# A change to a kernel

A Trainium2 kernel in Tile. Each change is traced through the code before it is run; then its result is given, and at the end why.

## The inputs

From the reference program:

~~~python
D_MODEL = 2048
BATCH = 1
SEQ = 128
DEPTH = 1
DEC_BATCH = 1
DEC_SEQ = 512
PAST_LEN = 256
GRID_W = 64
N_HEADS_A = 8
HEAD_K = 128
HEAD_V = 128
WIDTH_A = N_HEADS_A * HEAD_V
N_GROUPS_B = 8
GROUP_C = 128
WIDTH_B = N_GROUPS_B * GROUP_C
MIX_WIDTH = WIDTH_A + WIDTH_B
SGU_CHUNK = 128
DELTA_CHUNK = 64
SHORT_CONV = 5
FFN_CONV = 3
D_FF = 5632
N_MOD = 6
EPS = 1e-6
QK_WIDTH = N_HEADS_A * HEAD_K
QKV_WIDTH = 2 * QK_WIDTH + WIDTH_A
IN_OFFSETS = (QKV_WIDTH, QKV_WIDTH + WIDTH_A, QKV_WIDTH + WIDTH_A + 2 * N_HEADS_A,
              QKV_WIDTH + WIDTH_A + 4 * N_HEADS_A, QKV_WIDTH + WIDTH_A + 4 * N_HEADS_A + WIDTH_B)
P_IN = QKV_WIDTH + WIDTH_A + 4 * N_HEADS_A + 2 * WIDTH_B
kernel_name = "hybrid_gdn_gmlp_flow_step"
_first_inputs = setup_inputs
_narrow_inputs = setup_inputs
~~~

The reference program's inputs, by name, type and shape:

~~~text
x_prompt: float32 [1, 128, 2048]
x_sample: float32 [1, 512, 2048]
state_fwd: float32 [1, 1, 8, 128, 128]
state_bwd: float32 [1, 1, 8, 128, 128]
c: float32 [1, 2048]
c_ctx: float32 [2048]
w_ada: float32 [1, 2048, 12288]
b_ada: float32 [1, 12288]
norm1_w: float32 [1, 2048]
w_in: float32 [1, 2048, 6176]
conv_a_w: float32 [1, 1, 5, 3072]
a_log: float32 [1, 2, 8]
dt_bias: float32 [1, 2, 8]
gdn_norm_w: float32 [1, 128]
sgu_norm_w: float32 [1, 1024]
sgu_w: float32 [1, 8, 128, 128]
sgu_b: float32 [1, 8, 128]
w_out: float32 [1, 2048, 2048]
norm2_w: float32 [1, 2048]
w_up: float32 [1, 2048, 11264]
ffn_conv_w: float32 [1, 3, 3, 11264]
ffn_conv_b: float32 [1, 11264]
w_down: float32 [1, 5632, 2048]
final_norm_w: float32 [2048]
~~~

## The kernel

This version passes the check below. Parts that the changes do not touch are left out, as marked.

~~~python
from contextlib import ExitStack
import concourse.bass as bass
import concourse.tile as tile
from concourse import mybir
from concourse._compat import with_exitstack
F32 = mybir.dt.float32
F32R = mybir.dt.float32r
AF = mybir.ActivationFunctionType
ALU = mybir.AluOpType
PSUM = bass.MemoryType.PSUM
DRAM = bass.MemoryType.DRAM
D = 2048
KD = 16
TL, TC = 512, 128
T = TL + TC
HALF = 320
H = 8
NF = 44
EPS = 1e-6
CTX_OFF = 516
CONV_LEN = 644
ROWS, GW = 8, 64
NPAR = 5
LOG = False
PACK = (("ident", 128), ("b_ada", 6 * KD), ("n1w", KD), ("n2w", KD), ("fnw", KD), ("dmask", 256), ("a_log", 16),
        ("dt_bias", 16), ("i16", 16), ("rmask", 2), ("lv", 32), ("nl32", 32), ("i32", 32), ("conv_a", 120),
        ("gdn_w", 1), ("sgu_nw", 8))
class Light:
    def __init__(self, gen, deps=(), lat=0.0):
        self.gen, self.deps, self.lat = gen, deps, lat
        self.ready, self.done = None, None
class Weave:
    def __init__(self):
        self.t = 0.0
        self.lights = []
    def add(self, gen, deps=(), lat=0.0):
        x = Light(gen, deps, lat)
        self.lights.append(x)
        return x
    def _ready(self, x):
        if x.ready is None:
            if any(d.done is None for d in x.deps):
                return None
            x.ready = max([self.t if not x.deps else 0.0] + [d.done for d in x.deps]) + x.lat
        return x.ready
    def _advance(self, x):
        try:
            pe, lat = next(x.gen)
            self.t += pe
            x.ready = self.t + lat
        except StopIteration:
            x.done = self.t
            self.lights.remove(x)
    def poll(self):
        again = True
        while again:
            again = False
            for x in self.lights:
                r = self._ready(x)
                if r is not None and r <= self.t:
                    self._advance(x)
                    again = True
                    break
    def heavy(self, cost):
        self.t += cost
        self.poll()
    def finish(self, *xs):
        t0 = self.t
        while any(x.done is None for x in xs):
            rs = [(self._ready(x), n) for n, x in enumerate(self.lights)]
            r, n = min((r, n) for r, n in rs if r is not None)
            self.t = max(self.t, r)
            self._advance(self.lights[n])
        if LOG and self.t > t0 + 0.5:
            print(f"forced: {t0:.1f} -> {self.t:.1f}")
class Mark:
    def __init__(self, done=None):
        self.done = done
@with_exitstack
def hybrid_step_kernel(ctx: ExitStack, tc: tile.TileContext, i, o):
    nc = tc.nc
    V, S, G, PE, SY = nc.vector, nc.scalar, nc.gpsimd, nc.tensor, nc.sync
    ctx.enter_context(tc.manual_schedule())
    const = ctx.enter_context(tc.tile_pool(name="const", bufs=1))
    actp = ctx.enter_context(tc.tile_pool(name="act", bufs=16))
    wp = ctx.enter_context(tc.tile_pool(name="w", bufs=3))
    dram = ctx.enter_context(tc.tile_pool(name="dram", bufs=1, space=DRAM))
    psA = ctx.enter_context(tc.tile_pool(name="psA", bufs=2, space=PSUM))
    ps1 = ExitStack()
    psG = ps1.enter_context(tc.tile_pool(name="psG", bufs=3, space=PSUM))
    psB = ps1.enter_context(tc.tile_pool(name="psB", bufs=1, space=PSUM))
    wv = Weave()
    def gbank():
        return psG.tile([128, 512], F32, tag="g", name="g")
    def cload(name, shape):
        t = const.tile(shape, F32, name=name)
        SY.dma_start(out=t, in_=i[name])
        return t
    reqs = []
    def want(src, n):
        reqs.append((src, n))
    KP = 512
    for e in range(8):
        want(i["w_sv0"][e], KP)
        if e >= 3:
            want(i["w_h"][e - 3, 0], KP)
    for j in range(NPAR):
        want(i["w_h"][j, 1], KP)
    for m in range(NPAR, 32):
        for hf in range(2):
            want(i["w_h"][m, hf], KP)
    for ci in range(2):
        for pc in range(8):
            want(i["w_sv12"][ci, pc], 272)
    for nm, n in (("w_u", 8), ("w_out", KD)):
        for m in range(n):
            for hf in range(2):
                want(i[nm][m, hf], KP)
    for g in range(NF // 4):
        for n in range(4):
            for m in (2 * (4 * g + n), 2 * (4 * g + n) + 1):
                for hf in range(2):
                    want(i["w_up"][m, hf], KP)
            if n == 0 and g:
                for dp in range(8):
# ... lines 126 to 130 left out
    def load_to(r):
        while nxt["raw"] <= min(r, len(reqs) - 1):
            src, n = reqs[nxt["raw"]]
            raw = wp.tile([128, 1024], F32, tag="wraw", name="wraw")
            SY.dma_start(out=raw[:, :2 * n], in_=src)
            raws[nxt["raw"]] = raw
            nxt["raw"] += 1
    def conv_to(p):
        while nxt["conv"] <= min(p, 2 * len(reqs) - 1):
# ... lines 140 to 143 left out
            hi = wp.tile([128, KP], F32R, tag="whi", name="whi", bufs=4)
            lo = wp.tile([128, KP], F32R, tag="wlo", name="wlo", bufs=4)
# ... lines 146 to 150 left out
            nxt["conv"] += 1
    def piece():
        p = nxt["use"]
        nxt["use"] += 1
        conv_to(p + 2)
        load_to(p // 2 + 2)
        return pieces.pop(p)
    def new_act(k):
        return (actp.tile([128, T + 2], F32R, tag="ahi", name=f"ahi{k}"),
                actp.tile([128, T + 2], F32R, tag="alo", name=f"alo{k}"))
    def split(src, k):
        hi, lo = new_act(k)
        S.activation(out=hi[:, :T], in_=src, func=AF.Copy)
        V.tensor_tensor(out=lo[:, :T], in0=src, in1=hi[:, :T].bitcast(F32), op=ALU.subtract)
        return hi, lo
    def mm3(outs, wh, wl, xs, first, last, ext=0):
        for n, (a, b) in enumerate(((wl, xs[0]), (wh, xs[1]), (wh, xs[0]))):
            for hh in range(2):
                c = slice(hh * HALF, (hh + 1) * HALF + hh * ext)
                PE.matmul(out=outs[hh], lhsT=a, rhs=b[:, c], start=first and n == 0, stop=last and n == 2)
    def kprod(outs, acts, k0, k1, first, last, ext=0):
        for k in range(k0, k1):
            if k % 4 == 0:
                hi, lo = piece()
            c = slice(k % 4 * 128, (k % 4 + 1) * 128)
            mm3(outs, hi[:, c], lo[:, c], acts[k], first and k == k0, last and k == k1 - 1, ext)
            yield 0.82
    def pa_tile():
        pt = psA.tile([128, 2, 512], F32, tag="pA", name="pA")
        return pt, [pt[:, 0, :HALF], pt[:, 1, :HALF]]
    def proj(acts, k0=0, k1=KD, after=None):
        pt, outs = pa_tile()
        for k, c in enumerate(kprod(outs, acts, k0, k1, True, True), k0):
            wv.heavy(c)
            if after is not None:
                after(k)
        return pt
    c_pad = cload("c_pad", [128, KD, 32])
    S.activation(out=c_pad, in_=c_pad, func=AF.Silu)
    mods = const.tile([128, 6, KD, 2], F32, name="mods")
    scm = const.tile([128, 2, KD, 2], F32, name="scm")
    CH = [[(0, 2 * e), (0, 2 * e + 1), (1, 2 * e), (1, 2 * e + 1)] for e in range(8)]
# ... lines 193 to 197 left out
    cs = {}
    def ada_load_to(p, pool, last):
        while acur["n"] <= min(p, last):
            n = acur["n"]
            w = pool.tile([128, 2, 512], F32, tag="wada", name="wada")
            SY.dma_start(out=w, in_=i["w_ada"][n // 8, n % 8].rearrange("p (a b) -> p a b", a=2))
            aw[n] = w
            acur["n"] += 1
    def ada_piece(pa, ch, pc):
        w = aw.pop(ch * 8 + pc)
        for a in range(2):
            k = pc * 2 + a
            r = 32 * (k % 4)
            PE.matmul(out=pa[r:r + 32, :], lhsT=c_pad[:, k, :], rhs=w[:, a, :],
                      start=k < 4, stop=k >= 12, skip_group_check=True)
    def ada_finish(pa, ch, pool):
        asb = pool.tile([128, 512], F32, tag="asb", name="asb")
        S.activation(out=asb, in_=pa, func=AF.Copy)
        def rest():
# ... lines 217 to 220 left out
            am = pool.tile([128, 4, 2], F32, tag="am", name="am")
# ... lines 222 to 237 left out
    def ada_light(ch0, ch1, pool, spool, gap):
        for ch in range(ch0, ch1):
            pa = psB.tile([128, 512], F32, tag="pa", name="pa")
            for pc in range(8):
                ada_load_to(ch * 8 + pc + 1, pool, ch1 * 8 - 1)
                ada_piece(pa, ch, pc)
                yield 0.43, gap
            rest = ada_finish(pa, ch, spool)
            yield 0.0, 1.5
            rest()
            yield 0.43, gap
    def bcast_row(cols, get):
        a, b = get(), get()
        for c in range(5):
            PE.matmul(out=a[:, c * 128:(c + 1) * 128] if c < 4 else b[:, :128],
                      lhsT=cols[:, c:c + 1].to_broadcast([128, 128]), rhs=cs["ident"],
                      start=True, stop=True)
        return a, b
    def col_sums(acc, get):
        ps = get()
        for c in range(5):
            PE.matmul(out=ps[:, c:c + 1], lhsT=acc[:, c * 128:(c + 1) * 128], rhs=cs["ones"][:, 0:1],
                      start=True, stop=True)
        return ps
    def rsqrt5(ps, scale, eps, pool):
        r = pool.tile([128, 5], F32, tag="rs", name="rs")
        V.tensor_scalar(out=r, in0=ps[:, 0:5], scalar1=scale, scalar2=eps, op0=ALU.mult, op1=ALU.add)
        r2 = pool.tile([128, 5], F32, tag="rs2", name="rs2")
        G.tensor_tensor(out=r2, in0=r, in1=cs["mhalf"][:, 0:5], op=ALU.pow)
        return r2
    def sumsq(acc, src, first, pool, tag="sq"):
        if first:
            S.activation(out=acc, in_=src, func=AF.Square)
        else:
            sq = pool.tile([128, T], F32, tag=tag, name="sq")
            S.activation(out=sq, in_=src, func=AF.Square)
            V.tensor_tensor(out=acc, in0=acc, in1=sq, op=ALU.add)
    svss = const.tile([128, 5, 3], F32, name="svss")
    def sv_outs(n, get):
        a0, _ = pa_tile()
        a1, _ = pa_tile()
        g = get()
        return [a0[:, 0, :n], a0[:, 1, :n], a1[:, 0, :n], a1[:, 1, :n], g[:, :n]]
    def sv_k(outs, k, acts, wts, n):
        hi, lo = wts
        for t in range(5):
            tk = slice(t * 128, (t + 1) * 128)
            xh, xl = acts[k][0][:, tk], acts[k][1][:, tk]
            PE.matmul(out=outs[t], lhsT=xh, rhs=lo, start=k == 0, stop=False)
            PE.matmul(out=outs[t], lhsT=xh, rhs=hi, start=False, stop=False)
            PE.matmul(out=outs[t], lhsT=xl, rhs=hi, start=False, stop=k == KD - 1)
            yield 3 * n / 2400.0
    def sv_finish(outs, ci, col0, n, skip, get):
        for t in range(5):
            g = get()[:, :n]
            S.activation(out=g, in_=outs[t][:, skip:skip + n], func=AF.Gelu_apprx_tanh)
            G.dma_start(out=svd[:, t, col0:col0 + n], in_=g)
            S.activation(out=outs[t][:, skip:skip + n], in_=g, func=AF.Square, accum_out=svss[:, t, ci:ci + 1])
    mixd = dram.tile([KD, 128, T], F32, name="mixd")
    svd = dram.tile([128, 5, 1024], F32, name="svd")
    gcd = dram.tile([80, 128], F32, name="gcd")
    pard = dram.tile([NPAR, 128, 2, HALF], F32, name="pard")
    lbd = dram.tile([2, 128, 160], F32, name="lbd")
    abr = const.tile([128, 5, 32], F32, name="abr")
    hs = []
    with tc.tile_pool(name="start", bufs=1) as sp, tc.tile_pool(name="start2", bufs=2) as sp2, \
            tc.tile_pool(name="start7", bufs=6) as sp7:
        xs, xq = [], []
        for q in range(4):
            t = sp.tile([128, 4, T], F32, name=f"xq{q}")
            SY.dma_start(out=t, in_=i["xT"][:, q * 4:(q + 1) * 4, :])
            xq.append(t)
        pk = const.tile([128, sum(n for _, n in PACK)], F32, name="pk")
        SY.dma_start(out=pk, in_=i["pk"])
# ... lines 312 to 319 left out
        for nm, v, n in (("ones", 1.0, 128), ("half", 0.5, 8), ("mhalf", -0.5, 8)):
            cs[nm] = const.tile([128, n], F32, name=nm)
            V.memset(cs[nm], v)
        acc = sp.tile([128, T], F32, name="acc")
# ... lines 324 to 327 left out
        pa0 = psB.tile([128, 512], F32, tag="pa", name="pa")
        for pc in range(2):
# ... lines 330 to 333 left out
        bcs = sp.tile([128, T], F32, name="bcs")
        V.tensor_copy(out=bcs[:, :TL], in_=bc[0])
        V.tensor_copy(out=bcs[:, TL:], in_=bc[1][:, :TC])
        for k in range(2):
            V.tensor_tensor(out=xs[k], in0=xs[k], in1=bcs, op=ALU.mult)
        def modulate_k(k):
            x = xs[k]
            if k > 1:
                V.tensor_tensor(out=x, in0=x, in1=bcs, op=ALU.mult)
            for seg, r in ((slice(0, TL), 0), (slice(TL, T), 1)):
                V.tensor_scalar(out=x[:, seg], in0=x[:, seg], scalar1=scm[:, 0, k, r:r + 1],
                                scalar2=mods[:, 0, k, r:r + 1], op0=ALU.mult, op1=ALU.add)
            hs.append(split(x, k))
        pend = []
        outs = None
        def half_tile(j):
            pt, po = pa_half()
            for _ in kprod(po, hs, 0, 8, True, True):
                yield
            par = wp.tile([128, 1024], F32, tag="wraw", name="par")[:, 0:T].rearrange("p (a b) -> p a b", a=2)
            for hh in range(2):
                S.activation(out=par[:, hh, :], in_=pt[hh][:, :HALF], func=AF.Copy)
            G.dma_start(out=pard[j], in_=par)
        def pa_half():
            pt = [gbank(), gbank()]
            return pt, [p[:, :HALF] for p in pt]
        gq = []
        def g0():
            gq.append(0)
            return xq[3].rearrange("p a b -> p (a b)")[:, 480 * len(gq) - 480:480 * len(gq)]
        def sv_stage(e):
            for a in range(2):
                wts = piece()
                for _ in sv_k(outs, 2 * e + a, hs, wts, KP):
                    yield
            if e == 7:
                for t in range(5):
                    V.tensor_copy(out=abr[:, t, :], in_=outs[t][:, 0:32])
                sv_finish(outs, 0, 0, 480, 32, g0)
            if e >= 3:
                yield from half_tile(e - 3)
        def work(n):
            for _ in range(n):
                while pend:
                    if next(pend[0], 1) is None:
                        break
                    pend.pop(0)
        for e in range(8):
            pa = psB.tile([128, 512], F32, tag="pa", name="pa") if e else pa0
# ... lines 383 to 401 left out
    for nm in ("gc", "neg", "es", "egl", "beta"):
        gate[nm] = const.tile([128, 5, 2, H], F32, name=nm)
    dmask = cs["dmask"]
    def gates(gp):
        tri = hp.tile([128, 10, 128], F32, tag="DT", name="tri")[:, 0:4, :]
        G.dma_start(out=tri, in_=i["tri"])
        alog, dtb = cs["a_log"], cs["dt_bias"]
        yield 0.0, 0.0
        a = gp.tile([128, 5, 16], F32, name="a")
        V.tensor_tensor(out=a, in0=abr[:, :, 0:16], in1=dtb.unsqueeze(1).to_broadcast([128, 5, 16]),
                        op=ALU.add)
        e = gp.tile([128, 5, 16], F32, name="e")
        S.activation(out=e, in_=a, func=AF.Abs)
        S.activation(out=e, in_=e, func=AF.Exp, scale=-1.0)
        z = gp.tile([128, 5, 16], F32, name="z")
        V.tensor_scalar(out=z, in0=e, scalar1=2.0, scalar2=None, op0=ALU.add)
        V.reciprocal(out=z, in_=z)
        V.tensor_tensor(out=z, in0=z, in1=e, op=ALU.mult)
        z2 = gp.tile([128, 5, 16], F32, name="z2")
        V.tensor_tensor(out=z2, in0=z, in1=z, op=ALU.mult)
        p = gp.tile([128, 5, 16], F32, name="p")
        V.tensor_scalar(out=p, in0=z2, scalar1=1.0 / 17, scalar2=None, op0=ALU.mult)
        for n in (15, 13, 11, 9, 7, 5, 3):
            V.scalar_tensor_tensor(out=p, in0=p, scalar=1.0 / n, in1=z2, op0=ALU.add, op1=ALU.mult)
        V.scalar_tensor_tensor(out=p, in0=p, scalar=1.0, in1=z, op0=ALU.add, op1=ALU.mult)
        V.tensor_scalar(out=a, in0=a, scalar1=0.0, scalar2=None, op0=ALU.max)
        V.scalar_tensor_tensor(out=a, in0=p, scalar=2.0, in1=a, op0=ALU.mult, op1=ALU.add)
        S.activation(out=alog, in_=alog, func=AF.Exp)
        gl = gp.tile([128, 5, 2, H], F32, name="gl")
        V.scalar_tensor_tensor(out=gl.rearrange("p c d h -> p c (d h)"), in0=a, scalar=-1.0,
                               in1=alog.unsqueeze(1).to_broadcast([128, 5, 16]),
                               op0=ALU.mult, op1=ALU.mult)
        b = gate["beta"].rearrange("p c d h -> p c (d h)")
        S.activation(out=b, in_=abr[:, :, 16:32], func=AF.Exp, scale=-1.0)
        V.tensor_scalar(out=b, in0=b, scalar1=1.0, scalar2=None, op0=ALU.add)
        V.reciprocal(out=b, in_=b)
        yield 0.0, 9.0
        ps = gbank()
        pv = [ps[:, j * 80:(j + 1) * 80].rearrange("p (c d h) -> p c d h", c=5, d=2) for j in range(3)]
        for d in range(2):
            PE.matmul(out=pv[0][:, :, d, :], lhsT=tri[:, d, :], rhs=gl[:, :, d, :], start=True, stop=True)
            PE.matmul(out=pv[1][:, :, d, :], lhsT=tri[:, 2 + d, :], rhs=gl[:, :, d, :], start=True, stop=True)
        PE.matmul(out=pv[2], lhsT=cs["ones"], rhs=gl, start=True, stop=True)
        V.tensor_copy(out=gate["gc"], in_=pv[0])
        ghc = gp.tile([128, H, 5, 2], F32, name="ghc")
        for d in range(2):
            V.tensor_copy(out=ghc[:, :, :, d], in_=gate["gc"][:, :, d, :].rearrange("p c h -> p h c"))
        S.activation(out=gate["neg"], in_=pv[0], func=AF.Exp)
        V.tensor_scalar(out=gate["neg"], in0=gate["neg"], scalar1=-1.0, scalar2=None, op0=ALU.mult)
        S.activation(out=gate["es"], in_=pv[1], func=AF.Exp)
        S.activation(out=gate["egl"], in_=pv[2], func=AF.Exp)
        yield 1.1, 2.5
        pt = gbank()
        PE.transpose(out=pt[:80, :128], in_=ghc.rearrange("p h c d -> p (h c d)"), identity=cs["ident"])
        gr = hp.tile([128, 128], F32, tag="sqk", name="gr")[:80, :]
        V.tensor_copy(out=gr, in_=pt[:80, :128])
        G.dma_start(out=gcd, in_=gr)
        yield 0.1, 0.0
    hd = ExitStack()
    hp = hd.enter_context(tc.tile_pool(name="hd", bufs=1))
    hp2 = hd.enter_context(tc.tile_pool(name="hd2", bufs=2))
# ... lines 463 to 465 left out
    for n in range(2):
        pd = hp.tile([128, 648], F32, name=f"pad{n}")
        G.memset(pd, 0.0)
        pads.append(pd)
    UF = hp.tile([128, 10, 128], F32, name="UF")
    G.memset(UF, 0.0)
    T64 = hp.tile([128, 5, 64], F32, name="T64")
    G.memset(T64, 0.0)
    npad = [0]
    def off(c):
        return c * 128 if c < 4 else CTX_OFF
    def blk(b):
        return slice(32 * b, 32 * b + 32)
# ... lines 479 to 482 left out
    def load_part(j):
        t = wp.tile([128, 1024], F32, tag="wraw", name="part")[:, 0:T].rearrange("p (a b) -> p a b", a=2)
        SY.dma_start(out=t, in_=pard[j])
        return t
    def out_gate(pt, sg, j):
        src = pt[:, :, :HALF]
        if j < NPAR:
            part = load_part(j)
            yield 0.0, 3.0
            V.tensor_tensor(out=part, in0=src, in1=part, op=ALU.add)
            src = part
        S.activation(out=sg.rearrange("p (a b) -> p a b", a=2), in_=src, func=AF.Silu)
        yield 0.0, 0.0
    def conv(pt, idx, dst, j):
        part = None
        if j < NPAR:
# ... lines 499 to 507 left out
        yield 0.0, 1.0
        V.tensor_scalar(out=dst, in0=pd[:, 0:CONV_LEN], scalar1=cw[:, idx, 0:1], scalar2=None, op0=ALU.mult)
        for tp in range(1, 5):
            V.scalar_tensor_tensor(out=dst, in0=pd[:, tp:tp + CONV_LEN], scalar=cw[:, idx, tp:tp + 1],
                                   in1=dst, op0=ALU.mult, op1=ALU.add)
            yield 0.0, 0.8
        S.activation(out=dst, in_=dst, func=AF.Silu)
    dload = {}
    def delta_load(h):
        S0 = hp.tile([128, 2, 128], F32, tag="S0", name="S0")
        G.dma_start(out=S0, in_=i["states"][:, h].rearrange("d p e -> p d e"))
        R = hp.tile([128, 10, 128], F32, tag="R", name="R")
        G.dma_start(out=R, in_=gcd[10 * h:10 * h + 10, :].rearrange("u t -> (u t)").unsqueeze(0)
                    .to_broadcast([128, 1280]).rearrange("p (u t) -> p u t", u=10))
        dload[h] = (S0, R)
    def delta(h, KQ, Vt, sg, vfree, tails):
        gch, negh = gate["gc"][:, :, :, h], gate["neg"][:, :, :, h]
        esh, eglh, beh = gate["es"][:, :, :, h], gate["egl"][:, :, :, h], gate["beta"][:, :, :, h]
        S0, R = dload.pop(h)
        Kt = hp.tile([128, 5, 128], F32, tag="Kt", name="Kt")
        Vn = hp.tile([128, 5, 128], F32, tag="Vn", name="Vn")
        pk, pc = gbank(), gbank()
        for c in range(5):
            PE.transpose(out=pk[:, c * 128:(c + 1) * 128] if c < 4 else pc[:, 0:128],
                         in_=KQ[:, 0, off(c):off(c) + 128], identity=cs["ident"])
        V.tensor_copy(out=Kt[:, 0:4, :], in_=pk.rearrange("p (c t) -> p c t", c=4))
        V.tensor_copy(out=Kt[:, 4, :], in_=pc[:, 0:128])
        pv = gbank()
        ovs = [pv[:, c * 128:(c + 1) * 128] if c < 4 else pc[:, 128:256] for c in range(5)]
        for c in range(5):
            PE.transpose(out=ovs[c], in_=Vt[:, off(c):off(c) + 128], identity=cs["ident"])
        vfree.done = wv.t
        ssk = hp.tile([128, 5], F32, tag="ssk", name="ssk")
        sqk = hp.tile([128, 128], F32, tag="sqk", name="sqk")
        for c in range(5):
            S.activation(out=sqk, in_=Kt[:, c, :], func=AF.Square, accum_out=ssk[:, c:c + 1])
        DT = hp.tile([128, 10, 128], F32, tag="DT", name="DT")
        for c in range(5):
            for d in range(2):
                V.scalar_tensor_tensor(out=DT[:, 2 * c + d, :], in0=R[:, 2 * c + d, :],
                                       scalar=gch[:, c, d:d + 1], in1=dmask[:, d, :],
                                       op0=ALU.subtract, op1=ALU.add)
        S.activation(out=DT, in_=DT, func=AF.Exp)
        S.activation(out=R[:, 0:8, :], in_=R[:, 0:8, :], func=AF.Exp)
        V.tensor_scalar(out=ssk, in0=ssk, scalar1=EPS, scalar2=None, op0=ALU.add)
        nk = hp.tile([128, 5], F32, tag="nk", name="nk")
        G.tensor_tensor(out=nk, in0=ssk, in1=cs["half"][:, 0:5], op=ALU.pow)
        rk = hp.tile([128, 5], F32, tag="rk", name="rk")
        V.reciprocal(out=rk, in_=ssk)
        rb = hp.tile([128, 5, 2], F32, tag="rb", name="rb")
        V.tensor_tensor(out=rb, in0=beh, in1=rk.unsqueeze(2).to_broadcast([128, 5, 2]), op=ALU.mult)
        rbs = hp.tile([128, 5, 2], F32, tag="rbs", name="rbs")
        V.tensor_tensor(out=rbs, in0=rb, in1=esh, op=ALU.mult)
# ... lines 561 to 563 left out
        LT = hp.tile([128, 10, 128], F32, tag="LT", name="LT")
# ... lines 565 to 580 left out
        Ls = hp.tile([128, 10, 32], F32, tag="s1", name="Ls")
# ... lines 582 to 584 left out
        V.tensor_tensor(out=Ls, in0=Ls, in1=i32.unsqueeze(1).to_broadcast([128, 10, 32]), op=ALU.add)
        Ll = hp.tile([128, 10, 32], F32, tag="s3", name="Ll")
        V.transpose(out=Ll[:, 0::2, :], in_=Ls[:, 0::2, :])
        S.activation(out=Ll[:, 1::2, :], in_=Ls[:, 1::2, :], func=AF.Copy)
# ... lines 589 to 591 left out
        S.activation(out=KQ[:, 1, :], in_=KQ[:, 1, :], func=AF.Square)
        Lr = hp.tile([128, 10, 32], F32, tag="s2", name="Lr")
        V.transpose(out=Lr, in_=Ll)
# ... lines 595 to 598 left out
        scan = hp.tile([128, 20, 128], F32, tag="scan", name="scan")
# ... lines 600 to 605 left out
        W16 = hp.tile([128, 10, 16], F32, tag="W16", name="W16")
        tm = hp.tile([128, 10, 16], F32, tag="tm", name="tm")
        V.tensor_copy(out=W16, in_=i16.unsqueeze(1).to_broadcast([128, 10, 16]))
# ... lines 609 to 613 left out
        W = hp.tile([128, 10, 32], F32, tag="W", name="W")
        V.tensor_scalar(out=W[:, :, 0:16], in0=W16, scalar1=rmask[:, 0:1], scalar2=None, op0=ALU.mult)
        V.tensor_scalar(out=W[:, :, 16:32], in0=W16, scalar1=rmask[:, 1:2], scalar2=None, op0=ALU.mult)
        X = hp.tile([128, 10, 32], F32, tag="X", name="X")
        V.transpose(out=X, in_=W)
        yield 0.0, 1.0
        def quads(a, b):
            ps = gbank()
            p3 = ps[:, 0:320].rearrange("p (u t) -> p u t", u=10)
            for u in range(10):
                for q in range(4):
                    PE.matmul(out=p3[blk(q), u, :], lhsT=a[blk(q), u, :], rhs=b[blk(q), u, :],
                              start=True, stop=True)
            return p3
        p3 = quads(Lr, X)
        P = hp.tile([128, 10, 32], F32, tag="s1", name="P")
        V.tensor_tensor(out=P, in0=p3, in1=lv.unsqueeze(1).to_broadcast([128, 10, 32]), op=ALU.mult)
        yield 1.5, 0.9
        p3 = quads(W, P)
        Tt = hp.tile([128, 10, 32], F32, tag="s2", name="Tt")
        Uu = hp.tile([128, 10, 32], F32, tag="s3", name="Uu")
        V.tensor_tensor(out=Tt[:, 0::2, :], in0=X[:, 0::2, :], in1=p3[:, 0::2, :], op=ALU.add)
        V.tensor_tensor(out=Uu[:, 1::2, :], in0=X[:, 1::2, :], in1=p3[:, 1::2, :], op=ALU.add)
        V.transpose(out=Tt[:, 1::2, :], in_=Uu[:, 1::2, :])
        V.transpose(out=Uu[:, 0::2, :], in_=Tt[:, 0::2, :])
# ... lines 639 to 646 left out
        Q = hp.tile([128, 5, 32], F32, tag="Q", name="Q")
        V.tensor_copy(out=Q, in_=p3)
# ... lines 649 to 679 left out
        Q6 = hp.tile([128, 5, 64], F32, tag="Q6", name="Q6")
        V.tensor_copy(out=Q6, in_=p3)
        yield 1.1, 0.9
        p3 = gbank()[:, 0:320].rearrange("p (c t) -> p c t", c=5)
        for c in range(5):
            for d in range(2):
                lo, hi = halves[d], halves[1 - d]
                PE.matmul(out=p3[lo, c, :], lhsT=Q6[hi, c, :], rhs=UF[hi, 2 * c + d, hi],
                          start=True, stop=True)
        S.mul(out=UF[halves[0], 0::2, halves[1]], in_=p3[halves[0]], mul=-1.0)
        V.tensor_scalar(out=UF[halves[1], 1::2, halves[0]], in0=p3[halves[1]], scalar1=-1.0,
                        scalar2=None, op0=ALU.mult)
        yield 1.1, 0.5
        nst = hp.tile([128, 2, 128], F32, tag="nst", name="nst")
        sts = {0: S0[:, 0, :], 7: S0[:, 1, :]}
        for s in range(5):
            cd = [(s, 0), (3 - s, 1)] if s < 4 else [(4, 0), (4, 1)]
            pss, rr, vds = [], [], []
            for c, d in cd:
                ps = gbank()
                pss.append(ps)
                if s < 4:
                    PE.matmul(out=ps[:, 0:128], lhsT=KQ[:, 0, off(c):off(c) + 128], rhs=sts[2 * c + d],
                              start=True, stop=True)
                    r = hp.tile([128, 128], F32, tag=f"r{d}", name="r")
# ... lines 705 to 711 left out
            for n, (c, d) in enumerate(cd):
                PE.matmul(out=pss[n][:, 128:256], lhsT=UF[:, 2 * c + d, :], rhs=rr[n], start=True, stop=True)
                if s != 3:
                    vd = hp.tile([128, 128], F32, tag=f"vd{d}", name="vd")
# ... lines 716 to 733 left out
        G.dma_start(out=o["states"][:, h].rearrange("d p e -> p d e"), in_=nst)
        po, pc = gbank(), gbank()
        for c in range(5):
            oo = po[:, c * 128:(c + 1) * 128] if c < 4 else pc[:, 0:128]
            mms = [(scan[:, 8 + 2 * c + d, :], DT[:, 2 * c + d, :]) for d in range(2)]
            if c < 4:
                mms += [(sts[2 * c + d], R[:, 2 * c + d, :]) for d in range(2)]
            for n, (a, b) in enumerate(mms):
                PE.matmul(out=oo, lhsT=a, rhs=b, start=n == 0, stop=n == len(mms) - 1)
        if h + 1 < H:
            delta_load(h + 1)
        tails.append(wv.add(delta_tail(h, KQ, sg, scan, po, pc)))
        yield 3.9, 0.0
    def delta_tail(h, KQ, sg, scan, po, pc):
        y = scan[:, 0:5, :].rearrange("p a b -> p (a b)")
        for seg, pp in ((slice(0, TL), po), (slice(TL, T), pc[:, 0:TC])):
            S.activation(out=y[:, seg], in_=pp, func=AF.Square)
            V.scalar_tensor_tensor(out=sg[:, seg], in0=pp, scalar=gw, in1=sg[:, seg],
                                   op0=ALU.mult, op1=ALU.mult)
        for seg, o0 in ((slice(0, TL), 0), (slice(TL, T), CTX_OFF)):
            V.scalar_tensor_tensor(out=y[:, seg], in0=KQ[:, 1, o0:o0 + seg.stop - seg.start],
                                   scalar=128.0 * 128.0 * EPS, in1=y[:, seg], op0=ALU.mult, op1=ALU.add)
        yield 0.0, 2.6
        ps = col_sums(y, gbank)
        f = rsqrt5(ps, 1.0 / 128, 128.0 * EPS * EPS, hp)
        yield 1.1, 2.6
        b0, b1 = bcast_row(f, gbank)
        V.tensor_tensor(out=sg[:, :TL], in0=sg[:, :TL], in1=b0, op=ALU.mult)
        V.tensor_tensor(out=sg[:, TL:], in0=sg[:, TL:], in1=b1[:, :TC], op=ALU.mult)
        G.dma_start(out=mixd[h], in_=sg)
        yield 1.1, 0.0
    gpool = hd.enter_context(tc.tile_pool(name="gates", bufs=1))
    lg = wv.add(gates(gpool), [Mark(0.0)], 4.0)
    wv.poll()
    deltas, vfree, tails = [], [], []
    for h in range(H):
        if h > 1:
            wv.finish(deltas[h - 2])
            wv.finish(tails[h - 2])
        KQ = hp2.tile([128, 2, CONV_LEN], F32, tag="KQ", name="KQ")
        Vt = hp.tile([128, CONV_LEN], F32, tag="V", name="V")
        sg = hp2.tile([128, T], F32, tag="sg", name="sg")
        cl = []
        for j, dst in enumerate((KQ[:, 1, :], KQ[:, 0, :], Vt, None)):
# ... lines 778 to 783 left out
            else:
                cl.append(wv.add(out_gate(pt, sg, 4 * h + j)))
                wv.poll()
        deps = cl + [lg] + deltas[-1:]
        vfree.append(Mark())
        if h == 0:
            wv.finish(lg)
            delta_load(0)
        deltas.append(wv.add(delta(h, KQ, Vt, sg, vfree[-1], tails), deps, 0.3))
        if LOG:
            print(f"head {h} projected at {wv.t:.1f}", [d.done and round(d.done) for d in deltas])
    def g1():
        return hp2.tile([128, 272], F32, tag="svt", name="svt")
    for ci in (1, 2):
        outs = sv_outs(272, gbank)
        for k in range(KD):
            wts = piece()
            for c in sv_k(outs, k, hs, wts, 272):
                wv.heavy(c)
        sv_finish(outs, ci, 480 + 272 * (ci - 1), 272, 0, g1)
    rsv = hp.tile([128, 5], F32, name="rsv")
    def sv_norm():
        yield 0.0, 3.0
        rs = hp.tile([128, 5], F32, name="rs_sv")
        V.tensor_reduce(out=rs, in_=svss, axis=mybir.AxisListType.X, op=ALU.add)
        V.tensor_scalar(out=rs, in0=rs, scalar1=1.0 / 1024, scalar2=EPS, op0=ALU.mult, op1=ALU.add)
        G.tensor_tensor(out=rsv, in0=rs, in1=cs["mhalf"][:, 0:5], op=ALU.pow)
        yield 0.0, 1.5
    ln = wv.add(sv_norm())
    def sgu(g, pt):
        ug = hp2.tile([128, T], F32, tag="sg", name="ug")
        S.activation(out=ug.rearrange("p (a b) -> p a b", a=2), in_=pt[:, :, :HALF], func=AF.Gelu_apprx_tanh)
        sv = hp.tile([128, CONV_LEN], F32, tag="V", name="sv")[:, 0:T].rearrange("p (t c) -> p t c", t=5)
        SY.dma_start(out=sv, in_=svd[:, :, g * 128:(g + 1) * 128])
        wb = hp2.tile([128, 2, 128], F32, tag="sgwb", name="sgwb")
        SY.dma_start(out=wb, in_=i["sgu_wb"][:, g])
        yield 0.0, 4.0
        V.tensor_tensor(out=sv, in0=sv, in1=rsv.unsqueeze(2).to_broadcast([128, 5, 128]), op=ALU.mult)
        yield 0.0, 1.0
        pa, pb = gbank(), gbank()
        for t in range(5):
            PE.matmul(out=pa[:, t * 128:(t + 1) * 128] if t < 4 else pb[:, 0:128],
                      lhsT=sv[:, t, :], rhs=wb[:, 0, :], start=True, stop=True)
        mt = holds[8 + g].rearrange("p (t i) -> p t i", t=5)
        V.scalar_tensor_tensor(out=mt[:, 0:4, :], in0=pa.rearrange("p (t i) -> p t i", t=4),
                               scalar=snw[:, g:g + 1],
                               in1=wb[:, 1, :].unsqueeze(1).to_broadcast([128, 4, 128]),
                               op0=ALU.mult, op1=ALU.add)
        V.scalar_tensor_tensor(out=mt[:, 4, :], in0=pb[:, 0:128], scalar=snw[:, g:g + 1],
                               in1=wb[:, 1, :], op0=ALU.mult, op1=ALU.add)
        V.tensor_tensor(out=holds[8 + g], in0=holds[8 + g], in1=ug, op=ALU.mult)
        yield 1.1, 0.0
    holds = []
    def mix_load():
        for pool, tag, n in ((hp2, "KQ", 2), (hp2, "KQ", 2), (hp, "scan", 4), (hp, "LT", 2), (hp, "DT", 2),
                             (hp, "R", 2), (hp, "Kt", 1), (hp, "Vn", 1)):
            if tag == "KQ":
                t = pool.tile([128, 2, CONV_LEN], F32, tag=tag, name="mixh")[:, :, 0:T]
            else:
                t = pool.tile([128, 5 * n, 128], F32, tag=tag, name="mixh")
                t = t.rearrange("p (a b) c -> p a (b c)", a=n)
            holds.extend(t[:, a, :] for a in range(n))
        for k in range(8):
            (SY if k < 6 else G).dma_start(out=holds[k], in_=mixd[k])
        yield 0.0, 0.0
    ms = []
    def mix_split(k):
        if k < 14:
            ms.append(split(holds[k], k))
    sgs = []
    lm = wv.add(mix_load(), deltas + tails)
    for g in range(8):
        pt = proj(hs, after=mix_split if g == 7 else None)
        sgs.append(wv.add(sgu(g, pt), [ln, lm] + sgs[-1:]))
        wv.poll()
    wv.finish(sgs[6])
    ms.append(split(holds[14], 14))
    wv.finish(la, *deltas, *tails)
    def mix_last(k):
        if k == 14:
            wv.finish(sgs[7])
            ms.append(split(holds[15], 15))
    pt0 = proj(ms, after=mix_last)
    hd.close()
    x1p = ctx.enter_context(tc.tile_pool(name="x1", bufs=1))
    fp = ctx.enter_context(tc.tile_pool(name="ff", bufs=1))
    fp2 = ctx.enter_context(tc.tile_pool(name="ff2", bufs=2))
    x1, h2 = [], []
    fcw = fp.tile([128, 2 * NF, 9], F32, name="fcw")
    SY.dma_start(out=fcw, in_=i["ffn_w"])
    fcb = fp.tile([128, 2 * NF], F32, name="fcb")
    SY.dma_start(out=fcb, in_=i["ffn_b"])
    NP = (ROWS + 2) * (GW + 2)
    fpads = []
    for n in range(2):
        pd = fp.tile([128, NP + TC + 2], F32, name=f"fpad{n}")
        G.memset(pd, 0.0)
        fpads.append(pd)
    def residual(pt, k, m):
        x = x1[k]
        for seg, hh, b, r in ((slice(0, HALF), 0, slice(0, HALF), 0),
                              (slice(HALF, TL), 1, slice(0, TL - HALF), 0),
                              (slice(TL, T), 1, slice(TL - HALF, HALF), 1)):
            V.scalar_tensor_tensor(out=x[:, seg], in0=pt[:, hh, b], scalar=mods[:, m, k, r:r + 1],
                                   in1=x[:, seg], op0=ALU.mult, op1=ALU.add)
    def h2_split(k):
        hi, lo = new_act(k)
        for seg, r in ((slice(0, TL), 0), (slice(TL, T), 1)):
            sc = scm[:, 1, k, r:r + 1]
            S.activation(out=hi[:, seg], in_=x1[k][:, seg], func=AF.Copy, scale=sc)
            V.scalar_tensor_tensor(out=lo[:, seg], in0=x1[k][:, seg], scalar=sc,
                                   in1=hi[:, seg].bitcast(F32), op0=ALU.mult, op1=ALU.subtract)
        V.tensor_copy(out=hi[:, T:], in_=mods[:, 3, k, :])
        V.tensor_tensor(out=lo[:, T:], in0=mods[:, 3, k, :], in1=hi[:, T:].bitcast(F32), op=ALU.subtract)
        h2.append((hi, lo))
    with tc.tile_pool(name="ada2", bufs=2) as ap2, tc.tile_pool(name="ada1", bufs=1) as ap1:
        la = wv.add(ada_light(20, 24, ap2, ap1, 4.4))
        acc = fp.tile([128, T], F32, tag="bcs", name="acc")
        for k in range(KD):
            x = x1p.tile([128, T], F32, name=f"x1_{k}")
# ... lines 904 to 917 left out
    def norm2():
        yield 0.0, 10.0
        r2 = rsqrt5(col_sums(acc, gbank), 1.0 / D, EPS, fp)
        yield 0.6, 2.6
        bc = bcast_row(r2, gbank)
        bcs = fp.tile([128, T], F32, tag="bcs", name="bcs")
        S.activation(out=bcs[:, :TL], in_=bc[0], func=AF.Copy)
        S.activation(out=bcs[:, TL:], in_=bc[1][:, :TC], func=AF.Copy)
        bcss.append(bcs)
        yield 1.1, 0.0
    ln2 = wv.add(norm2())
    with tc.tile_pool(name="gg", bufs=5) as ggp:
        def up(m, tag):
            pt, _ = pa_tile()
            for c in kprod([pt[:, 0, :HALF], pt[:, 1, :HALF + 2]], h2, 0, KD, True, True, 2):
                wv.heavy(c)
            acc = fp2.tile([128, T], F32, tag=tag, name=tag)
            return acc, wv.add(upconv(m, pt, acc), [ln2])
        def upconv(m, pt, acc):
# ... lines 937 to 940 left out
            wsh = fp2.tile([128, 2], F32, tag="wsh", name="wsh")
# ... lines 942 to 971 left out
        def gate_mul(gt, vl, hi, lo):
            S.activation(out=gt, in_=gt, func=AF.Silu)
            yield 0.0, 0.8
            V.tensor_tensor(out=vl, in0=gt, in1=vl, op=ALU.mult)
            S.activation(out=hi, in_=vl, func=AF.Copy)
            yield 0.0, 0.8
            V.tensor_tensor(out=lo, in0=vl, in1=hi.bitcast(F32), op=ALU.subtract)
        def gated(n):
            gt, l1 = up(2 * n, "gt")
            vl, l2 = up(2 * n + 1, "vl")
            hi = ggp.tile([128, T], F32R, tag="ghi", name="ghi")
            lo = ggp.tile([128, T], F32R, tag="glo", name="glo")
            return (hi, lo), wv.add(gate_mul(gt, vl, hi, lo), [l1, l2], 0.0)
        def down(g, gs, ls):
            def part(d, q0, q1):
                (hi, lo), pt = ws[d], pts[d]
                for q in range(q0, q1):
                    c = slice(q * 128, (q + 1) * 128)
                    mm3([pt[:, 0, :HALF], pt[:, 1, :HALF]], hi[:, c], lo[:, c], gs[q], q == 0, q == 3)
                    wv.heavy(0.82)
# ... lines 992 to 994 left out
            for d in range(KD):
                if d not in ws:
                    for e in range(d, max(d + 1, early)):
                        ws[e] = piece()
                        pts[e] = psD.tile([128, 2, 512], F32, tag="d", name="d")
# ... lines 1000 to 1008 left out
        for g in range(NF // 4):
            cur = []
            for n in range(4):
                cur.append(gated(4 * g + n))
                if g == 0 and n == 0:
                    wv.finish(ln2)
                    ps1.close()
                    psD = ctx.enter_context(tc.tile_pool(name="psD", bufs=2, space=PSUM))
# ... lines 1017 to 1020 left out
        facc = fp.tile([128, T], F32, tag="bcs", name="facc")
        fnw = cs["fnw"]
        down(NF // 4 - 1, [x[0] for x in prev], [x[1] for x in prev])
        pt, _ = pa_tile()
        r2 = rsqrt5(col_sums(facc, lambda: pt[:, 0, :]), 1.0 / D, EPS, fp)
        pt, _ = pa_tile()
        bc = bcast_row(r2, iter([pt[:, 0, :], pt[:, 1, :]]).__next__)
        bcs = fp.tile([128, T], F32, tag="bcs", name="rf")
        S.activation(out=bcs[:, :TL], in_=bc[0], func=AF.Copy)
        V.tensor_copy(out=bcs[:, TL:], in_=bc[1][:, :TC])
# ... lines 1031 to 1033 left out
OUTS = {"y": (128, KD, T), "states": (2, H, 128, 128)}
def layout(**x):
# ... lines 1036 to 1038 left out
    A = {}
# ... lines 1040 to 1056 left out
    def tiles(w):
        n = w.shape[1] // 128
        return w.reshape(2, 8, 128, n, 128).transpose(3, 0, 2, 1, 4).reshape(n, 2, 128, 1024)
    A["w_h"] = tiles(w[:, :4096]).reshape(4, 8, 2, 128, 1024).transpose(1, 0, 2, 3, 4).reshape(32, 2, 128, 1024)
    A["w_u"] = tiles(w[:, 4128:5152])
    def rows(w):
        return w.reshape(8, 2, 128, w.shape[1]).transpose(0, 2, 1, 3).reshape(8, 128, -1)
    sv = w[:, 5152:]
# ... lines 1065 to 1097 left out
def kernel(**inputs):
# ... lines 1099 to 1103 left out
    ins = {k: nc.dram_tensor(f"in_{k}", v.shape, F32, kind="ExternalInput").ap() for k, v in arrays.items()}
    outs = {k: nc.dram_tensor(f"out_{k}", s, F32, kind="ExternalOutput").ap() for k, s in OUTS.items()}
# ... lines 1106 to 1112 left out
~~~

## The check

Each version is built for the chip and then run in the instruction-level simulator with its race detector on. The run must end, and the outputs must be finite and agree with the reference within bounds. A version can fail by a data race, a semaphore race, a deadlock, NaN or inf, wrong values, a read of memory that it has not written, or a refusal by the build. The simulator fills memory that was never written with NaN and refuses most reads of bytes that still belong to an earlier tile. Tile gives a tile its slot at its first write; tiles of one tag take their slots in the order in which the code first writes them, while other ready work may be reordered; a deadlock over slots is found when the kernel is built.

## Change 1, to the kernel above

~~~diff
--- before.py
+++ after.py
@@ -21,6 +21,7 @@
 CONV_LEN = 644
 ROWS, GW = 8, 64
 NPAR = 5
+SVAT = (1, 3, 5)
 LOG = False
 PACK = (("ident", 128), ("b_ada", 6 * KD), ("n1w", KD), ("n2w", KD), ("fnw", KD), ("dmask", 256), ("a_log", 16),
         ("dt_bias", 16), ("i16", 16), ("rmask", 2), ("lv", 32), ("nl32", 32), ("i32", 32), ("conv_a", 120),
@@ -109,9 +110,11 @@
     for m in range(NPAR, 32):
         for hf in range(2):
             want(i["w_h"][m, hf], KP)
-    for ci in range(2):
-        for pc in range(8):
-            want(i["w_sv12"][ci, pc], 272)
+        if m % 4 == 3 and m // 4 in SVAT:
+            u = SVAT.index(m // 4)
+            for pc in range(8):
+                for ci in ((u,) if u < 2 else (0, 1)):
+                    want(i["w_sv12"][ci, pc], 272)
     for nm, n in (("w_u", 8), ("w_out", KD)):
         for m in range(n):
             for hf in range(2):
@@ -273,6 +276,7 @@
             S.activation(out=sq, in_=src, func=AF.Square)
             V.tensor_tensor(out=acc, in0=acc, in1=sq, op=ALU.add)
     svss = const.tile([128, 5, 3], F32, name="svss")
+    rsv = const.tile([128, 5], F32, name="rsv")
     def sv_outs(n, get):
         a0, _ = pa_tile()
         a1, _ = pa_tile()
@@ -512,18 +516,18 @@
                                    in1=dst, op0=ALU.mult, op1=ALU.add)
             yield 0.0, 0.8
         S.activation(out=dst, in_=dst, func=AF.Silu)
-    dload = {}
+    dload, tailed = {}, [Mark() for _ in range(H)]
     def delta_load(h):
-        S0 = hp.tile([128, 2, 128], F32, tag="S0", name="S0")
+        S0 = hp.tile([128, 2, 128], F32, tag="S0", name="S0", bufs=2)
         G.dma_start(out=S0, in_=i["states"][:, h].rearrange("d p e -> p d e"))
-        R = hp.tile([128, 10, 128], F32, tag="R", name="R")
+        R = hp.tile([128, 10, 128], F32, tag="LT", name="Rr")
         G.dma_start(out=R, in_=gcd[10 * h:10 * h + 10, :].rearrange("u t -> (u t)").unsqueeze(0)
                     .to_broadcast([128, 1280]).rearrange("p (u t) -> p u t", u=10))
         dload[h] = (S0, R)
     def delta(h, KQ, Vt, sg, vfree, tails):
         gch, negh = gate["gc"][:, :, :, h], gate["neg"][:, :, :, h]
         esh, eglh, beh = gate["es"][:, :, :, h], gate["egl"][:, :, :, h], gate["beta"][:, :, :, h]
-        S0, R = dload.pop(h)
+        S0, Rr = dload.pop(h)
         Kt = hp.tile([128, 5, 128], F32, tag="Kt", name="Kt")
         Vn = hp.tile([128, 5, 128], F32, tag="Vn", name="Vn")
         pk, pc = gbank(), gbank()
@@ -544,11 +548,12 @@
         DT = hp.tile([128, 10, 128], F32, tag="DT", name="DT")
         for c in range(5):
             for d in range(2):
-                V.scalar_tensor_tensor(out=DT[:, 2 * c + d, :], in0=R[:, 2 * c + d, :],
+                V.scalar_tensor_tensor(out=DT[:, 2 * c + d, :], in0=Rr[:, 2 * c + d, :],
                                        scalar=gch[:, c, d:d + 1], in1=dmask[:, d, :],
                                        op0=ALU.subtract, op1=ALU.add)
         S.activation(out=DT, in_=DT, func=AF.Exp)
-        S.activation(out=R[:, 0:8, :], in_=R[:, 0:8, :], func=AF.Exp)
+        R = hp.tile([128, 8, 128], F32, tag="R", name="R")
+        S.activation(out=R, in_=Rr[:, 0:8, :], func=AF.Exp)
         V.tensor_scalar(out=ssk, in0=ssk, scalar1=EPS, scalar2=None, op0=ALU.add)
         nk = hp.tile([128, 5], F32, tag="nk", name="nk")
         G.tensor_tensor(out=nk, in0=ssk, in1=cs["half"][:, 0:5], op=ALU.pow)
@@ -690,6 +695,8 @@
         V.tensor_scalar(out=UF[halves[1], 1::2, halves[0]], in0=p3[halves[1]], scalar1=-1.0,
                         scalar2=None, op0=ALU.mult)
         yield 1.1, 0.5
+        if h + 1 < H:
+            delta_load(h + 1)
         nst = hp.tile([128, 2, 128], F32, tag="nst", name="nst")
         sts = {0: S0[:, 0, :], 7: S0[:, 1, :]}
         for s in range(5):
@@ -740,8 +747,6 @@
                 mms += [(sts[2 * c + d], R[:, 2 * c + d, :]) for d in range(2)]
             for n, (a, b) in enumerate(mms):
                 PE.matmul(out=oo, lhsT=a, rhs=b, start=n == 0, stop=n == len(mms) - 1)
-        if h + 1 < H:
-            delta_load(h + 1)
         tails.append(wv.add(delta_tail(h, KQ, sg, scan, po, pc)))
         yield 3.9, 0.0
     def delta_tail(h, KQ, sg, scan, po, pc):
@@ -761,7 +766,46 @@
         V.tensor_tensor(out=sg[:, :TL], in0=sg[:, :TL], in1=b0, op=ALU.mult)
         V.tensor_tensor(out=sg[:, TL:], in0=sg[:, TL:], in1=b1[:, :TC], op=ALU.mult)
         G.dma_start(out=mixd[h], in_=sg)
+        tailed[h].done = wv.t
         yield 1.1, 0.0
+    def sv_unit(u):
+        if u < 2:
+            a0, a1 = pa_tile()[0], pa_tile()[0]
+            outs = [a0[:, 0, :272], a0[:, 1, :272], a1[:, 0, :272], a1[:, 1, :272]]
+            jobs = [(k, (u,), range(4)) for k in range(KD)]
+        else:
+            a0 = pa_tile()[0]
+            outs = [a0[:, 0, :272], a0[:, 1, :272]]
+            jobs = [(2 * pc + a, (ci,), (4,)) for pc in range(8) for ci in range(2) for a in range(2)]
+        for k, (ci,), ts in jobs:
+            hi, lo = piece()
+            for t in ts:
+                out = outs[t] if u < 2 else outs[ci]
+                xh, xl = (x[:, t * 128:(t + 1) * 128] for x in hs[k])
+                PE.matmul(out=out, lhsT=xh, rhs=lo, start=k == 0, stop=False)
+                PE.matmul(out=out, lhsT=xh, rhs=hi, start=False, stop=False)
+                PE.matmul(out=out, lhsT=xl, rhs=hi, start=False, stop=k == KD - 1)
+                wv.heavy(0.345)
+        gs = []
+        for n in range(0, len(outs), 2):
+            g = wp.tile([128, 1024], F32, tag="wraw", name="svg")[:, 0:544].rearrange("p (a b) -> p a b", a=2)
+            for a in range(2):
+                S.activation(out=g[:, a, :], in_=outs[n + a], func=AF.Gelu_apprx_tanh)
+            dst = svd[:, n:n + 2, 480 + 272 * u:752 + 272 * u] if u < 2 else \
+                svd[:, 4, 480:1024].rearrange("p (a b) -> p a b", a=2)
+            G.dma_start(out=dst, in_=g)
+            gs += [g[:, 0, :], g[:, 1, :]]
+        junk = gbank()[:, :272]
+        for n, g in enumerate(gs):
+            t, ci = (n, 1 + u) if u < 2 else (4, 1 + n)
+            S.activation(out=junk, in_=g, func=AF.Square, accum_out=svss[:, t, ci:ci + 1])
+    def sv_norm():
+        yield 0.0, 3.0
+        rs = hp.tile([128, 5], F32, name="rs_sv")
+        V.tensor_reduce(out=rs, in_=svss, axis=mybir.AxisListType.X, op=ALU.add)
+        V.tensor_scalar(out=rs, in0=rs, scalar1=1.0 / 1024, scalar2=EPS, op0=ALU.mult, op1=ALU.add)
+        G.tensor_tensor(out=rsv, in0=rs, in1=cs["mhalf"][:, 0:5], op=ALU.pow)
+        yield 0.0, 1.5
     gpool = hd.enter_context(tc.tile_pool(name="gates", bufs=1))
     lg = wv.add(gates(gpool), [Mark(0.0)], 4.0)
     wv.poll()
@@ -792,28 +836,14 @@
         deltas.append(wv.add(delta(h, KQ, Vt, sg, vfree[-1], tails), deps, 0.3))
         if LOG:
             print(f"head {h} projected at {wv.t:.1f}", [d.done and round(d.done) for d in deltas])
-    def g1():
-        return hp2.tile([128, 272], F32, tag="svt", name="svt")
-    for ci in (1, 2):
-        outs = sv_outs(272, gbank)
-        for k in range(KD):
-            wts = piece()
-            for c in sv_k(outs, k, hs, wts, 272):
-                wv.heavy(c)
-        sv_finish(outs, ci, 480 + 272 * (ci - 1), 272, 0, g1)
-    rsv = hp.tile([128, 5], F32, name="rsv")
-    def sv_norm():
-        yield 0.0, 3.0
-        rs = hp.tile([128, 5], F32, name="rs_sv")
-        V.tensor_reduce(out=rs, in_=svss, axis=mybir.AxisListType.X, op=ALU.add)
-        V.tensor_scalar(out=rs, in0=rs, scalar1=1.0 / 1024, scalar2=EPS, op0=ALU.mult, op1=ALU.add)
-        G.tensor_tensor(out=rsv, in0=rs, in1=cs["mhalf"][:, 0:5], op=ALU.pow)
-        yield 0.0, 1.5
-    ln = wv.add(sv_norm())
+        if h in SVAT:
+            sv_unit(SVAT.index(h))
+        if h == SVAT[2]:
+            ln = wv.add(sv_norm())
     def sgu(g, pt):
-        ug = hp2.tile([128, T], F32, tag="sg", name="ug")
+        ug = hp.tile([128, CONV_LEN], F32, tag="V", name="ug")[:, 0:T]
         S.activation(out=ug.rearrange("p (a b) -> p a b", a=2), in_=pt[:, :, :HALF], func=AF.Gelu_apprx_tanh)
-        sv = hp.tile([128, CONV_LEN], F32, tag="V", name="sv")[:, 0:T].rearrange("p (t c) -> p t c", t=5)
+        sv = wp.tile([128, 1024], F32, tag="wraw", name="sv")[:, 0:T].rearrange("p (t c) -> p t c", t=5)
         SY.dma_start(out=sv, in_=svd[:, :, g * 128:(g + 1) * 128])
         wb = hp2.tile([128, 2, 128], F32, tag="sgwb", name="sgwb")
         SY.dma_start(out=wb, in_=i["sgu_wb"][:, g])
@@ -824,37 +854,53 @@
         for t in range(5):
             PE.matmul(out=pa[:, t * 128:(t + 1) * 128] if t < 4 else pb[:, 0:128],
                       lhsT=sv[:, t, :], rhs=wb[:, 0, :], start=True, stop=True)
-        mt = holds[8 + g].rearrange("p (t i) -> p t i", t=5)
+        mf = early[g % 2] if g < EARLY else holds[8 + g]
+        mt = mf.rearrange("p (t i) -> p t i", t=5)
         V.scalar_tensor_tensor(out=mt[:, 0:4, :], in0=pa.rearrange("p (t i) -> p t i", t=4),
                                scalar=snw[:, g:g + 1],
                                in1=wb[:, 1, :].unsqueeze(1).to_broadcast([128, 4, 128]),
                                op0=ALU.mult, op1=ALU.add)
         V.scalar_tensor_tensor(out=mt[:, 4, :], in0=pb[:, 0:128], scalar=snw[:, g:g + 1],
                                in1=wb[:, 1, :], op0=ALU.mult, op1=ALU.add)
-        V.tensor_tensor(out=holds[8 + g], in0=holds[8 + g], in1=ug, op=ALU.mult)
+        V.tensor_tensor(out=mf, in0=mf, in1=ug, op=ALU.mult)
+        if g < EARLY:
+            G.dma_start(out=mixd[8 + g], in_=mf)
         yield 1.1, 0.0
-    holds = []
+    EARLY = 5
+    early, holds, ms, sgs = [], [], [], []
+    def early_alloc():
+        t = hp2.tile([128, 2, CONV_LEN], F32, tag="KQ", name="mixe")
+        early.extend(t[:, a, 0:T] for a in range(2))
+        yield 0.0, 0.0
     def mix_load():
-        for pool, tag, n in ((hp2, "KQ", 2), (hp2, "KQ", 2), (hp, "scan", 4), (hp, "LT", 2), (hp, "DT", 2),
-                             (hp, "R", 2), (hp, "Kt", 1), (hp, "Vn", 1)):
-            if tag == "KQ":
-                t = pool.tile([128, 2, CONV_LEN], F32, tag=tag, name="mixh")[:, :, 0:T]
-            else:
-                t = pool.tile([128, 5 * n, 128], F32, tag=tag, name="mixh")
-                t = t.rearrange("p (a b) c -> p a (b c)", a=n)
-            holds.extend(t[:, a, :] for a in range(n))
+        for t in (hp.tile([128, 20, 128], F32, tag="scan", name="mixh"), hp.tile([128, 10, 128], F32, tag="LT", name="mixh"),
+                  hp.tile([128, 10, 128], F32, tag="DT", name="mixh"), UF):
+            t = t.rearrange("p a b -> p (a b)").rearrange("p (a b) -> p a b", b=T)
+            holds.extend(t[:, a, :] for a in range(t.shape[1]))
+        t = hp2.tile([128, 2, CONV_LEN], F32, tag="KQ", name="mixh")
+        holds.extend(t[:, a, 0:T] for a in range(2))
+        holds.append(hp.tile([128, 5, 128], F32, tag="Kt", name="mixh").rearrange("p a b -> p (a b)"))
+        holds.extend(early)
+        holds.append(hp.tile([128, 5, 128], F32, tag="Vn", name="mixh").rearrange("p a b -> p (a b)"))
         for k in range(8):
             (SY if k < 6 else G).dma_start(out=holds[k], in_=mixd[k])
         yield 0.0, 0.0
-    ms = []
+    def mix_load2():
+        for k in range(8, 8 + EARLY):
+            (SY if k < 7 + EARLY else G).dma_start(out=holds[k], in_=mixd[k])
+        yield 0.0, 0.0
     def mix_split(k):
         if k < 14:
             ms.append(split(holds[k], k))
-    sgs = []
-    lm = wv.add(mix_load(), deltas + tails)
+    lm = wv.add(mix_load(), deltas + tailed)
+    le = wv.add(early_alloc(), [deltas[6], tailed[6]])
     for g in range(8):
+        if g == 7:
+            wv.finish(lm, lm2)
         pt = proj(hs, after=mix_split if g == 7 else None)
-        sgs.append(wv.add(sgu(g, pt), [ln, lm] + sgs[-1:]))
+        sgs.append(wv.add(sgu(g, pt), [ln, le] + vfree[-1:] + ([lm] if g >= EARLY else []) + sgs[-1:]))
+        if g == EARLY - 1:
+            lm2 = wv.add(mix_load2(), [lm, sgs[-1]])
         wv.poll()
     wv.finish(sgs[6])
     ms.append(split(holds[14], 14))
~~~

### Trace

1. Hunks in order.
- `SVAT = (1, 3, 5)`: the `w_sv12` requests move to after m = 7, 15 and 23; in unit 2 both ci follow each pc.
- `rsv` moves to `const`.
- `S0` gets bufs=2. The loaded row tile `Rr` takes tag `LT`, and `R` becomes `[128, 8, 128]`, written by the Exp.
- `delta_load(h + 1)` moves ahead of the scan loop.
- `tailed` marks are added.
- `sv_unit` uses psA, `wraw` and one psG bank; `sv_norm` moves with it.
- `ug` goes to tag `V`, `sv` to tag `wraw`.
- `early`, `mix_load`, `mix_load2` and the deps are redone. `svt` is gone.

2. Request order against use. Unit 0 runs after head 1, whose last tile is m = 7. The requests hold (ci=0, pc 0..7), two pieces each, 16 in all, and the jobs are k = 0..15 with one `piece()` each. Unit 1 is the same with ci=1 after m = 15. Unit 2 requests (pc,0),(pc,1) and its jobs run pc, ci, a, so 32 pieces match. `w_u` follows m = 31, and 16 requests became 32 in total (8+8+16). Unit 2 reloads all weights for t = 4 only. The counts agree.

3. Accumulation groups. In units 0 and 1, t = 0..3 go to `a0[:,0]`, `a0[:,1]`, `a1[:,0]`, `a1[:,1]`, each in its own 2 KiB bank. The first product at k = 0 has start, and stop comes at k = 15. In unit 2, ci 0 and 1 sit in two banks and k = 2pc+a starts at 0 for each. The Trainium skill's PSUM page says that a starting matmul clears bits over its whole bank; no two open groups share one, so no sum is lost.

4. Sums and DRAM. Units 0 and 1 write `svss[:, 0..3, 1+u]`; unit 2 writes t=4, ci 1 and 2. Column 0 comes from `sv_finish` at e = 7. All 15 entries exist before `ln` is added at h = 5. `svd` columns 480:752 and 752:1024 are covered for t 0..3, and 480:1024 for t=4. The destination `[128,2,272]` matches `g`. `junk` is PSUM fp32 written by ScalarE, which is legal.

5. Can `sv_unit` block on psA? Both slots last held the tiles of j=2 and j=3. For unit 0 those are m = 6 and 7, not below `NPAR`, so `out_gate` reads without a part load once polled. The conv dependencies are in left-out lines. If j=2 waits on `vfree[h-1]`, that mark is set at the first step of delta h-1, whose predecessor is forced by `wv.finish(deltas[h - 2])` at the head's start. The readers are therefore emitted before the unit on the printed lines.

6. Can `svg` in `wraw` block? At the last (odd) piece of request r, `conv_to(p + 2)` has converted both halves of r+1 and `load_to` has loaded r+2. Two of the three slots have all their readers emitted, and at most two `svg` tiles take them. The next raw r+3 may wait for r+2's second half, whose conversion needs nothing later on SY. `sv` in `sgu` holds a slot for about 5 us of model time, while one request lasts 6.6 us; reaching its slot again takes about three loads. No cycle forms.

7. Does `junk` find a bank? Delta holds `pss` (two banks) in a scan step. `po, pc` pass to the tail, which is ready as soon as it is added and runs in the same poll. The old loop held one `gbank` for a whole stage, so one momentary bank fits in three.

8. Tag `LT`. The order is Rr(h), LT(h), Rr(h+1), LT(h+1). Rr(h)'s last printed read is `S.activation(out=R, in_=Rr[:, 0:8, :]`, before LT(h) is created. Rr(h+1) is written after the last `UF` update. A use of LT(h) inside the scan loop would matter, but lines 705-711 and 716-733 are left out; the printed scan operands are `KQ`, `UF`, `rr`, `scan`, `DT`, `R` and `sts`. `R` is read finally as `R[:, 2 * c + d, :]` with c < 4, so index 7 at most. That fits eight rows, and rows 8 and 9 were never exponentiated before.

9. `S0`: `sts` keeps `S0(h)` through the output matmuls while `S0(h+1)` loads into the second slot. `S0(h+2)` comes in delta h+1, after delta h has ended. This is ordered.

10. `holds` indices: `scan` 2560/640 = 4 (0..3), `LT` 4,5, `DT` 6,7, `UF` 8,9, `KQ` 10,11, `Kt` 12, `early` 13,14, `Vn` 15. That is sixteen. `mix_load2` reads 8..12 from `mixd`, which sgu 0..4 wrote through `early[g % 2]`. sgu 5, 6, 7 write holds 13, 14, 15. sgu 5 overwrites `early[0]` after the DMA of g=4, which Tile orders.

11. Could `mix_load` run before `early_alloc`, leaving `early` empty? `lm` stands before `le` in the list, but needs `tailed[7]`. Tail 7 is added after `le`, so a poll that finds tail 6 done reaches `le` before tail 7; in `finish`, `le` has the smaller ready time. The list is filled first.

12. Tag `KQ`: mixe takes the slot of KQ(6), whose readers end by `tailed[6]`. mixh is first written at k = 10 in `mix_load2`, after sgu 4, and KQ(7) is finished by `tailed[7]`. `UF` is overwritten only after all deltas. `tailed[h].done` is set after the `mixd[h]` DMA is emitted, so the reads of 0..7 follow their writes.

13. sgu start and psA. proj 2 needs sgu 0's read of its tile. sgu 0 needs `vfree[-1]`, delta 6 and tail 6. Delta 7 starts a few us after head 7's conv, while two projections last 26 us. Delta 6 and its tail have head 7's 52 us plus that. sgu 5 needs delta 7 and tail 7 by proj 7, and `wv.finish(lm, lm2)` covers those. `ug` on tag `V` follows `vfree[-1]` and `sgs[-1]`, so Vt's last reads are already emitted.

14. `mix_split` at k ≤ 13 uses 8..12 after `lm2`; 13 comes from sgu 5, which has proj 7 up to k = 13 to run. Holds 14 and 15 follow `finish`. Space: `S0` +1 KiB, `R` -1 KiB, `svt` -2.1 KiB, so it shrinks. The name `early` also appears in `down`, where lines 992-994 are left out.

15. Weighing: no fault was followed to an end. The riskiest new access is `Rr(h+1)` landing in `LT`'s single slot in mid-delta, closed on the printed lines by `delta_load` standing after the last `UF` update. Next is `early` on KQ(6)'s slot, closed by `le`'s deps. The forecast is that the version passes, with some doubt left for unseen scan lines and the modelled timing.

Verdict before the run: it passes the check (chance of passing: 82 in 100).

### Result

The version passed the check.

## Why change 1 passed

A near version produced NaN or inf:

~~~text
NonfiniteError: mixd_84 has 81920 nan elements, 100%
~~~

From that version to this one:

~~~diff
--- before.py
+++ after.py
@@ -517,5 +517,5 @@
             yield 0.0, 0.8
         S.activation(out=dst, in_=dst, func=AF.Silu)
-    dload = {}
+    dload, tailed = {}, [Mark() for _ in range(H)]
     def delta_load(h):
         S0 = hp.tile([128, 2, 128], F32, tag="S0", name="S0", bufs=2)
@@ -767,4 +767,5 @@
         V.tensor_tensor(out=sg[:, TL:], in0=sg[:, TL:], in1=b1[:, :TC], op=ALU.mult)
         G.dma_start(out=mixd[h], in_=sg)
+        tailed[h].done = wv.t
         yield 1.1, 0.0
     def sv_unit(u):
@@ -892,6 +893,6 @@
         if k < 14:
             ms.append(split(holds[k], k))
-    lm = wv.add(mix_load(), deltas + tails)
-    le = wv.add(early_alloc(), [deltas[6], tails[6]])
+    lm = wv.add(mix_load(), deltas + tailed)
+    le = wv.add(early_alloc(), [deltas[6], tailed[6]])
     for g in range(8):
         if g == 7:
~~~

The place most easily broken is `lm = wv.add(mix_load(), deltas + tailed)`. `mix_load` reads `mixd[0..7]`, and `mixd[7]` is written only by `G.dma_start(out=mixd[h], in_=sg)` in head 7's `delta_tail`. The deciding rule is in the code: a light waits only for the objects in its list when it is added, and `deltas + tails` copies `tails` at that moment. `tails` gains an entry only when `delta` reaches its end. With the `sv_unit` calls now inside the head loop, no heavy work separates the last head from `wv.add(mix_load()...)`, so head 7's tail is not in the list yet.

The near version did that. Its message, `mixd_84 has 81920 nan elements, 100%`, fits one head's slab, 128 x 640 = 81920, read before its write was issued; head 7 is the likely one, as the message names no index. Here `tailed` holds eight `Mark`s from the start, and `tailed[h].done = wv.t` is set after the `mixd` DMA is emitted. `_ready` returns `None` until all are set.

In the kernel before the change, `deltas + tails` stood after the `for ci in (1, 2)` loop, about 54 us of modelled matmul work, likely enough for delta 7 to run and append its tail.

On a chip. No chip run of this version is shown, and a pass in the simulator leaves that open.

The trace in hindsight. The forecast was right. Step 12 decided it: "`tailed[h].done` is set after the `mixd[h]` DMA is emitted, so the reads of 0..7 follow their writes", with step 11 on the need for `tailed[7]`. The trace did not spell out why `tails` would fail: the list is copied before head 7's tail exists. Step 15 ranked `Rr` in `LT` as riskiest; the near run points to the `mixd` order instead. Steps 5 and 8 rested partly on left-out lines (conv's dependencies, the scan operands), and steps 6 and 13 on modelled time; the pass settles these doubts for this build in the simulator.

To carry over. When work is moved away from before a scheduler call that takes a growing list as dependencies, check which entries the list holds at that call, and that every producer of the DRAM data to be read is among them.
